# A change to a kernel

A Trainium2 kernel in raw Bass. Each change is traced through the code before it is run; then its result is given, and at the end why.

## The inputs

From the reference program:

~~~python
D_MODEL = 2048
BATCH = 1
SEQ = 256
DEPTH = 2
CHUNK = 64
Q_BLOCK = 128
MLA_HEADS = 8
MLA_Q_RANK = 512
MLA_KV_RANK = 512
MLA_NOPE = 128
MLA_ROPE = 64
MLA_V = 128
ROPE_THETA = 10000.0
GLA_HEADS = 4
GLA_DK = 128
GLA_DV = 256
GLA_GATE_RANK = 16
GLA_GATE_NORM = 16.0
SGU_BLOCK = 128
SGU_DFF = 2 * D_MODEL
SGU_HALF = SGU_DFF // 2
SGU_GROUPS = 16
SGU_GROUP_DIM = SGU_HALF // SGU_GROUPS
N_EXPERTS = 16
N_GROUPS = 4
EXPERTS_PER_GROUP = N_EXPERTS // N_GROUPS
GROUP_SCORE_K = 2
TOP_K = 2
D_EXPERT = 512
ALPHA = (2.0 * DEPTH) ** 0.25
BETA = (8.0 * DEPTH) ** -0.25
EPS = 1e-6
N_EVEN = (DEPTH + 1) // 2
N_ODD = DEPTH // 2
EVEN_WIDTHS = (MLA_Q_RANK, MLA_KV_RANK, MLA_ROPE,
               GLA_HEADS * GLA_DK, GLA_HEADS * GLA_DK, GLA_HEADS * GLA_DV,
               GLA_GATE_RANK, GLA_HEADS * GLA_DV)
EVEN_SPLITS = tuple(int(c) for c in np.cumsum(EVEN_WIDTHS)[:-1])
EVEN_IN = int(sum(EVEN_WIDTHS))
MIX_WIDTH = MLA_HEADS * MLA_V + GLA_HEADS * GLA_DV
~~~

The reference program's inputs, by name, type and shape:

~~~text
x: float32 [1, 256, 2048]
positions: int32 [1, 256]
ev_w_in: float32 [1, 2048, 4176]
ev_q_norm: float32 [1, 512]
ev_kv_norm: float32 [1, 512]
ev_w_uq: float32 [1, 512, 8, 192]
ev_w_ukv: float32 [1, 512, 8, 256]
ev_w_gk2: float32 [1, 16, 512]
ev_b_gk2: float32 [1, 512]
ev_gla_norm: float32 [1, 256]
ev_w_out: float32 [1, 2048, 2048]
od_w_in: float32 [1, 2048, 4096]
od_sgu_ln_g: float32 [1, 2048]
od_sgu_ln_b: float32 [1, 2048]
od_w_s: float32 [1, 16, 128, 128]
od_b_s: float32 [1, 16, 128]
od_w_out: float32 [1, 2048, 2048]
ln_mix_g: float32 [2, 2048]
ln_mix_b: float32 [2, 2048]
ln_ffn_g: float32 [2, 2048]
ln_ffn_b: float32 [2, 2048]
router_w: float32 [2048, 16]
router_b: float32 [16]
moe_w_gate: float32 [2, 16, 2048, 512]
moe_w_up: float32 [2, 16, 2048, 512]
moe_w_down: float32 [2, 16, 512, 2048]
~~~

## The kernel

This version passes the check below. Parts that the changes do not touch are left out, as marked.

~~~python
from contextlib import ExitStack
import numpy as np
import concourse.bass as bass
from concourse import mybir
ALU = mybir.AluOpType
ACT = mybir.ActivationFunctionType
AX_X = mybir.AxisListType.X
F32 = mybir.dt.float32
F32R = mybir.dt.float32r
I32 = mybir.dt.int32
P = 128
D = 2048
SEQ = 256
TT = SEQ // P
KT = D // P
NB = 512
NBLK = D // NB
# ... lines 18 to 27 left out
NEXP, NGRP, EPG, DEXP = 16, 4, 4, 512
CAP = 64
NQUAD = NEXP // 4
# ... lines 31 to 40 left out
RC = 32
# ... lines 42 to 47 left out
SB_MOE0 = SB_OUT0 + NBLK
SB_IN1 = SB_MOE0 + 3 * NEXP
SB_OUT1 = SB_IN1 + 8
SB_MOE1 = SB_OUT1 + NBLK
# ... lines 52 to 57 left out
def fills(Q):
    return 8 * Q + (8 if isinstance(Q, int) and Q > NQUAD + WIDE_Q else 0)
def outs(Q):
    return 4 * Q + (4 if isinstance(Q, int) and Q > NQUAD + WIDE_Q else 0)
def ring():
    seen, group, before = [0, 0, 0], [], []
    for sb in range(SB_END):
        if sb < SB_OUT0:
            g = sb % 2
        elif SB_MOE0 <= sb < SB_IN1:
            g = (sb - SB_MOE0) % 3
        elif sb >= SB_MOE1:
# ... lines 70 to 75 left out
        before.append(seen[g])
        seen[g] += 1
    return group, before
GROUP, LANDED = ring()
def landed_before(sb, j):
    moe = sum(SB_MOE0 <= k < SB_IN1 and GROUP[k] == GROUP[sb] for k in range(sb))
    return LANDED[sb] - (moe if j % 2 else 0)
# ... lines 83 to 89 stand in the diff
def dense(sb):
    return sb if sb < SB_MOE0 else sb - 3 * NEXP
POOL_BLOCK = SB_IN1
# ... lines 93 to 100 left out
for _n, _w in [("ident", P), ("lower", P), ("ones", P), ("suffix", P), ("chunk_of", 2), ("iota0", P),
               ("inv_freq", HALF), ("fold", NEXP), ("before", EPG * EPG), ("sixteen", NEXP), ("quarters", 2 * MORE), ("number", NEXP), ("late", NEXP)]:
    CONST[_n] = (_at, _at + _w)
    _at += _w
CW = _at
def constants():
# ... lines 107 to 111 left out
    put("ident", np.eye(P))
    put("lower", i[:, None] < i[None, :])
    put("ones", 1.0)
# ... lines 115 to 121 left out
    put("before", np.where(k[None, :] < k[:, None], 0.0, TINY).reshape(1, -1))
# ... lines 123 to 146 left out
FILL_AT = {(n, i): k for k, (n, i, _) in enumerate(FILLS)}
# ... lines 148 to 151 left out
def build(nc, A, out):
    with ExitStack() as ctx:
        def sem(name):
            return ctx.enter_context(nc.semaphore(name))
        at = [0]
        def sb(name, shape, dt=F32, offset=None):
            size = 4 * int(np.prod(shape[1:]))
            if offset is None:
                offset = at[0]
                at[0] += (size + 31) // 32 * 32
            return nc.alloc_sbuf_tensor_at(name, shape, dt, offset=base + offset)
# ... lines 163 to 168 left out
        X = sb("X", [P, TT, D])
        t_at = at[0]
        T_hi = sb("T_hi", [P, KT * SEQ], F32R)
        T_lo = sb("T_lo", [P, KT * SEQ], F32R)
        rows_at = at[0]
        rows = sb("rows", [P, NBLK, 2, NB])
        x0T = sb("x0T", [P, KT, SEQ], offset=rows_at)
        mix_rows = sb("mix_rows", [2 * NBLK, NB], offset=rows_at)
        const = sb("const", [P, CW])
        rw = sb("rw", [P, KT, RC])
        rbias = sb("rbias", [P, NEXP])
# ... lines 180 to 186 stand in the diff
        b_at = at[0]
        xT_hi = T_hi[:, :].rearrange("p (t s) -> p t s", t=KT)
        xT_lo = T_lo[:, :].rearrange("p (t s) -> p t s", t=KT)
        x_hi = T_hi[:, :].rearrange("p (a d) -> p a d", a=TT)
        x_lo = T_lo[:, :].rearrange("p (a d) -> p a d", a=TT)
        def cst(name, n=P):
            a, b = CONST[name]
            return const[0:n, a:b]
        ident = cst("ident")
# ... lines 196 to 257 left out
        rank = moe_buf("rank", [P, TT, NEXP])
# ... lines 259 to 262 left out
        hot = moe_buf("hot", [P, 4, NEXP])
# ... lines 264 to 266 left out
        mix_hi = moe_buf("mix_hi", [2 * NBLK, NB], F32R)
        mix_lo = moe_buf("mix_lo", [2 * NBLK, NB], F32R)
# ... lines 269 to 281 left out
        spare = [small[:, 58 + i:59 + i] for i in range(8)]
        bank = [ctx.enter_context(nc.psum_tensor(f"bank{i}", [P, NB], F32)) for i in range(8)]
        ident_in, const_in, rows_in, ws_in = sem("ident_in"), sem("const_in"), sem("rows_in"), sem("ws_in")
        xT_in = [sem(f"xT_in{q}") for q in range(4)]
        x_in = sem("x_in")
        out_stored = sem("out_stored")
        t_filled, t_high, t_low = sem("t_filled"), sem("t_high"), sem("t_low")
        gemm_out_a, gemm_out_v = sem("gemm_out_a"), sem("gemm_out_v")
        rows_used = sem("rows_used")
        ln_recip, ln_root, ln_shift, ln_scaled, x_ready = (sem(n) for n in ("ln_recip", "ln_root", "ln_shift",
                                                                              "ln_scaled", "x_ready"))
        r_filled, r_out, logits_out = sem("r_filled"), sem("r_out"), sem("logits_out")
        att_filled, att_out_a, att_out_v = sem("att_filled"), sem("att_out_a"), sem("att_out_v")
        bias_in = sem("bias_in")
        trig_ready, trig_done = sem("trig_ready"), sem("trig_done")
        kr_filled, lr_ready = sem("kr_filled"), sem("lr_ready")
        rms_sq, rms_rec, rms_root, c_normed, kr_rotated, ones_set = (sem(n) for n in (
            "rms_sq", "rms_rec", "rms_root", "c_normed", "kr_rotated", "ones_set"))
        z_soft, logg_ready, kdec_ready, go_silu, ob_sq, ob_rec, ob_root = (sem(n) for n in (
            "z_soft", "logg_ready", "kdec_ready", "go_silu", "ob_sq", "ob_rec", "ob_root"))
        qr_rotated, s_shifted, p_ready = (sem(n) for n in ("qr_rotated", "s_shifted", "p_ready"))
# ... lines 303 to 308 stand in the diff
        sgu_filled, sgu_out, wsT_copied, wsT_ready, v_ready, moe_over = (sem(n) for n in (
            "sgu_filled", "sgu_out", "wsT_copied", "wsT_ready", "v_ready", "moe_over"))
        chain_a, chain_v = sem("chain_a"), sem("chain_v")
        early_in = sem("early_in")
        landed = [[sem(f"landed{g}{j}") for j in range(4)] for g in range(3)]
        hi_done, lo_done_v, lo_done_p, used = sem("hi_done"), sem("lo_done_v"), sem("lo_done_p"), sem("used")
        place_r_ready, twice_ready, ident_ready = (sem(n) for n in ("place_r_ready", "twice_ready", "ident_ready"))
        xg_fill, xg_out_a, xg_out_v = sem("xg_fill"), sem("xg_out_a"), sem("xg_out_v")
        gu_out, turned = sem("gu_out"), sem("turned")
        silu_done, h_done = sem("silu_done"), sem("h_done")
        cur_ready, weight_ready, slots_filled, slots_out = (sem(n) for n in (
            "cur_ready", "weight_ready", "slots_filled", "slots_out"))
        y_hi_done, y_lo_done, scat_fill, acc_done = (sem(n) for n in ("y_hi_done", "y_lo_done", "scat_fill", "acc_done"))
        over_landed, over_pe, over_act, over_dve = ([sem(f"over{layer}_{n}") for layer in range(DEPTH)]
# ... lines 323 to 326 left out
        class Chain:
# ... lines 328 to 332 left out
            def wait(self):
                self.eng.wait_ge(self.s, self.n)
# ... lines 335 to 363 left out
        class Units:
# ... lines 365 to 378 left out
            def landed(self, q, pos):
# ... lines 380 to 382 left out
                before = LANDED[self.sb0 + s // 4] - (1 if s >= 10 and self.sb0 == SB_MOE1 else 0)
# ... lines 384 to 400 left out
        def _(sp):
# ... lines 402 to 408 left out
            sp.dma_start(const[:], A["const"]).then_inc(ident_in, 16)
# ... lines 410 to 441 left out
            def experts(layer):
                U = Units(layer)
                number = {}
                def body(q, first, last):
# ... lines 446 to 462 left out
                    def up_gate(pos, e):
                        for j in range(4):
                            fetch(pos + 2 * j, e, 0, j)
# ... lines 466 to 475 left out
            def overflow(layer):
                sp.wait_ge(flag_ready, layer + 1)
                many = sp.value_load(flag[0:1, layer:layer + 1])
                with sp.If(many > CAP):
                    sp.wait_ge(used, 4 * (SB_MOE0, SB_MOE1)[layer] + 12 * NEXP)
                    for r in range(1, ROUNDS):
                        with sp.Fori(0, NEXP) as e:
                            base = len(OVER_PE) * NEXP * (r - 1)
                            def two(before, src):
                                sp.wait_ge(over_pe[layer], len(OVER_PE) * e + (base + OVER_PE.index(before) + 1))
# ... lines 486 to 501 left out
            for k in range(TT * NBLK):
                n, a = k // TT, k % TT
                sp.wait_ge(x_ready, 3 * TT * NBLK + k + 1)
                sp.dma_start(out_v[:, a, n * NB:(n + 1) * NB], X[:, a, n * NB:(n + 1) * NB]).then_inc(out_stored, 16)
            sp.wait_ge(out_stored, 16 * TT * NBLK)
        @block.gpsimd
        def _(pool):
# ... lines 509 to 514 left out
            def load_mix(layer):
                for i, v in enumerate((A["ln_mix_g"], A["ln_mix_b"])):
                    pool.dma_start(mix_rows[i * NBLK:(i + 1) * NBLK, :],
                                   v[layer:layer + 1].rearrange("o (n c) -> (o n) c", n=NBLK)).then_inc(mix_in, 16)
# ... lines 519 to 555 left out
        def _(pe):
# ... lines 557 to 569 left out
            def gemm_unit(sb, pair, j, n=NB, low=None):
                if low is not None:
                    pe.wait_ge(lo_done_v, low)
# ... lines 573 to 742 left out
            for i in range(6):
                b = begin("pT", i)
                pe.wait_ge(p_ready, 1 if i < 2 else 2)
                for k in range(4):
# ... lines 747 to 751 left out
                    ins = pe.transpose(b[:, k * P:(k + 1) * P], src, ident)
# ... lines 753 to 765 left out
            def router_tokens(layer, q, a):
# ... lines 767 to 771 left out
                for c in range(4):
                    t = 4 * q + c
                    ins = pe.transpose(bank[4 + a][:, c * P:(c + 1) * P], X[:, a, t * P:(t + 1) * P], ident)
                ins.then_inc(r_filled, 1)
            def logits(layer, q):
                if q == 0:
                    pe.wait_ge(rw_scaled, layer + 1)
                pe.wait_ge(r_out, 8 * layer + 2 * q + 2)
                for c in range(4):
                    t = 4 * q + c
# ... lines 782 to 791 stand in the diff
                    if b >= 2:
                        pe.wait_ge(gemm_out_v, ev0 + 2 * (b - 1))
# ... lines 794 to 800 left out
            out_projection(0, SB_OUT0, IN0_FULL + 1, T_OUT0,
                           lambda a, t: H[:, a, (GV, 0)[t // 8] + t % 8 * P:(GV, 0)[t // 8] + t % 8 * P + P],
# ... lines 803 to 835 stand in the diff
                    dst = bank[0][:, 64 + 32 * a:64 + 32 * a + NEXP]
                    if a:
                        pe.matmul(dst, cst("ones"), sel[:, 0, :], start=True, stop=False)
# ... lines 839 to 845 stand in the diff
                    if down_rows is None:
                        pe.wait_ge(x_low, 8 * (Q // NQUAD) + 2 * (q // 2) + 2)
                    if q in (1, 2) and down_rows is not None:
                        pe.wait_ge(y_lo_done, down_rows + q - 1)
                    if q >= 3:
# ... lines 851 to 859 left out
            def gather_wide(Q, down_rows):
                for t in range(KT):
                    if t in (1, 2):
                        pe.wait_ge(y_lo_done, down_rows + t - 1)
# ... lines 864 to 872 left out
            def experts(layer):
                U = Units(layer)
                pe.wait_ge(place_r_ready, NQUAD * layer + 1)
                gather(NQUAD * layer, 4, range(4))
                def body(q, first, last):
                    Q = NQUAD * layer + q
# ... lines 879 to 901 left out
                    def turn(e):
                        E = 4 * Q + e
                        pe.wait_ge(gu_out, E + 1)
                        ge(pe, acc_done, 8 * (E - 1))
                        for c in range(4):
                            for h in range(2):
                                ins = pe.matmul(bank[6 + h][:, c * CAP:(c + 1) * CAP], gu_s[halves[h], c * P:(c + 1) * P],
                                                const[halves[h], halves[h]], start=True, stop=True)
                        if is_wide(layer, q, e):
                            for c in range(4):
                                ins = pe.matmul(bank[6][:, (4 + c) * CAP:(5 + c) * CAP], gu_x[:, c * P:(c + 1) * P],
                                                cst("quarters"), start=True, stop=True)
                        ins.then_inc(turned, 1)
# ... lines 915 to 932 left out
                    def up_gate(pos, e, after):
                        ge(pe, gu_out, 4 * Q + e)
                        wide = is_wide(layer, q, e)
                        for j in range(4):
                            if e == 0:
                                for s in (xg_out_a, xg_out_v):
                                    pe.wait_ge(s, outs(Q) + (8 if wide else j + 1))
                            two_units(pos + 2 * j, bank[0],
                                      lambda c: xg[:, 4 * j + c, e * CAP:(e + 1) * CAP], j == 0, j == 3, again=wide)
                            if wide and j % 2:
                                four_units(pos + 2 * j - 2, j)
                            after(j)
                    def down(pos, e, following, between=None):
                        E = 4 * Q + e
                        pe.wait_ge(h_done, E + 1)
                        for p in range(2):
                            ge(pe, y_lo_done, 2 * E + (0 if is_wide(layer, q, e - 1) else p - 1))
                            two_units(pos + 2 * p, bank[2 + p], lambda c: hT[e % 2][:, c, 0:CAP], True, True)
                            if p == 0 and following is not None:
                                turn(following)
                                slots(following)
                            if p == 0 and between:
                                between()
                    def down_wide(pos, e, following):
# ... lines 957 to 970 left out
                        turn(following)
                        slots(following)
                    def first_sums(e, following):
                        if following is not None:
                            pe.wait_ge(h_done, 4 * Q + following + 1)
                        if not is_wide(layer, q, e):
# ... lines 977 to 1003 stand in the diff
                    if not last:
                        pe.wait_ge(place_r_ready, Q + 2)
# ... lines 1006 to 1009 left out
                        else:
                            gather(Q + 1, 4, down_rows=2 * (4 * Q + 2) + 1)
# ... lines 1012 to 1020 left out
            def overflow(layer):
                P_, A_, V_ = over_pe[layer], over_act[layer], over_dve[layer]
                for r in range(1, ROUNDS):
                    with pe.Fori(0, NEXP) as e:
# ... lines 1025 to 1045 left out
                        def two_units(i, dst, cols, first, last):
# ... lines 1047 to 1081 left out
            first_block(SB_IN1, T_IN1, lambda a, t: X[:, a, t * P:(t + 1) * P],
                        lambda q, a: pe.wait_ge(x_ready, 8 + 2 * q + a + 1))
# ... lines 1084 to 1099 left out
            for b in range(2, 8):
                pe.wait_ge(gemm_out_a, IN0_FULL + 1 + 2 * (b - 1))
                gemm_block(SB_IN1 + b, b % 2)
                if b == 2:
                    pe.wait_ge(wsT_copied, 1)
                    pe.transpose(bank[4][:, 0:GROUPS], bs[:, :], const[0:GROUPS, 0:GROUPS]).then_inc(sgu_filled, 1)
# ... lines 1106 to 1116 left out
        def _(act):
            chain = Chain(act, chain_a)
            def split(sb, n=NB, js=range(4), h=None, count=None):
                for j in js:
                    if count is None:
                        h, before = GROUP[sb], landed_before(sb, j)
                    else:
                        before = count
                    act.wait_ge(landed[h][j], 16 * before + 16)
# ... lines 1126 to 1158 left out
            def out_blocks(layer, sb0):
                split(sb0 + 1)
                for b in range(1, NBLK):
# ... lines 1162 to 1164 left out
                    if b == 1:
                        act.copy(ident_r[:], ident).then_inc(ident_ready, 1)
# ... lines 1167 to 1214 left out
            for a in range(TT):
                b = filled("z", a)
                chain(act.activation(la[:, a, :], b[:], ACT.Abs))
                chain.wait()
                chain(act.activation(la[:, a, :], la[:, a, :], ACT.Exp, scale=-1.0))
                chain.wait()
# ... lines 1221 to 1237 left out
            for a in range(TT):
                v = H[:, a, GO:W_IN]
                act.activation(v, v, ACT.Silu).then_inc(go_silu, 1)
# ... lines 1241 to 1278 left out
            def tokens_out(Q, wide=False, qs=(0, 2, 4, 6)):
                for t in range(0, KT if wide else 0, 2):
                    act.wait_ge(xg_fill, fills(Q) + t + 1)
                    gained(xg[:, t, :].rearrange("p (e s) -> p e s", e=4),
                           bank[1 + t % 3][:].rearrange("p (e k s) -> p e k s", e=4, k=2)[:, :, 0, :], t)
                    gained(xg_x[:, t, :], bank[1 + t % 3][:, CAP:ALL], t).then_inc(xg_out_a, 1)
                for q in () if wide else qs:
                    act.wait_ge(xg_fill, fills(Q) + q + 1)
                    for c in range(2):
                        ins = gained(xg[:, 2 * q + c, :], bank[1 + q % 3][:, c * 4 * CAP:(c + 1) * 4 * CAP], 2 * q + c)
                    ins.then_inc(xg_out_a, 1)
            def experts(layer):
                U = Units(layer)
                def body(q, first, last):
                    Q = NQUAD * layer + q
                    def up_gate(pos, e):
                        act.wait_ge(used, U.used(q, pos + 7))
                        ge(act, turned, 4 * Q + e)
                        if is_wide(layer, q, e):
                            act.copy(gu_x[:], bank[1][:])
                        act.copy(gu_s[:], bank[0][:]).then_inc(gu_out, 1)
# ... lines 1300 to 1341 left out
                    if not last:
                        tokens_out(Q + 1, is_wide(layer, q, 4))
# ... lines 1344 to 1346 left out
            def overflow(layer):
                P_, A_ = over_pe[layer], over_act[layer]
                for r in range(1, ROUNDS):
                    with act.Fori(0, NEXP) as e:
# ... lines 1351 to 1362 left out
                        act.activation(gsil[:, :, 0:CAP], bank[6][:, 0:4 * CAP].rearrange("p (c s) -> p c s", c=4),
                                       ACT.Silu).then_inc(A_, 1)
# ... lines 1365 to 1367 left out
            def moe(layer):
                sb0 = (SB_MOE0, SB_MOE1)[layer]
                ln = (0, 3)[layer]
                def high(n):
                    for a in range(TT):
                        act.wait_ge(ln_scaled, TT * NBLK * ln + 2 * n + a + 1)
# ... lines 1374 to 1380 left out
                act.activation(spare[4 * layer + 1], ident[:, 0:1], ACT.Sigmoid)
                act.wait_ge(ln_shift, ln + 1)
                scaled(X, 0, 0)
                act.wait_ge(logits_ready, layer + 1)
                act.activation(route[:, 0], route[:, 11], ACT.Sigmoid).then_inc(sigm_done, 1)
                scaled(X, 0, 1)
# ... lines 1387 to 1399 stand in the diff
                with act.If(many > CAP):
                    act.wait_ge(scat_fill, 8 * NEXP * (layer + 1))
# ... lines 1402 to 1422 left out
            for b in range(2, NBLK):
# ... lines 1424 to 1430 left out
            for b in range(NBLK):
# ... lines 1432 to 1438 left out
        def _(dve):
            chain = Chain(dve, chain_v)
            def split(sb, n=NB, js=range(4), h=None):
                if h is None:
# ... lines 1443 to 1454 left out
            def first_block(sb, t0, done=0):
# ... lines 1456 to 1460 left out
                split(sb, js=[2, 3])
                for g in range(4, 8):
# ... lines 1463 to 1469 stand in the diff
                chain.wait()
# ... lines 1471 to 1476 stand in the diff
            def gained(k, x, signal, ms, after=lambda m: None):
                for i, m in enumerate([*ms, None]):
                    if m is not None:
                        v = x[:, m % TT, m // TT * NB:(m // TT + 1) * NB]
                        dve.wait_ge(ln_scaled, TT * NBLK * k + m + 1)
                        chain(dve.tensor_tensor(v, v, rows[:, m // TT, 0, :], ALU.mult))
                    if i:
                        p = ms[i - 1]
                        v = x[:, p % TT, p // TT * NB:(p // TT + 1) * NB]
                        dve.wait_ge(chain_v, chain.n - (0 if m is None else 1))
                        dve.tensor_tensor(v, v, rows[:, p // TT, 1, :], ALU.add).then_inc(signal, 1)
                        after(p)
            def layer_norm(k, x, signal, after=lambda m: None):
                moments(k)
                dve.wait_ge(rows_in, 32 * {1: 1, 2: 2, 4: 3}[k])
                gained(k, x, signal, range(TT * NBLK), after)
# ... lines 1493 to 1511 left out
            chain.wait()
            for a in range(TT):
                chain(dve.tensor_scalar(ropet[:, 2, a, :], cst("inv_freq"), posf[:, a:a + 1], None, ALU.mult))
            chain.wait()
            ang, sarg, carg, tmp = (ropet[:, i] for i in (2, 0, 1, 3))
            chain(dve.tensor_scalar(tmp, ang, 1.0 / (2 * np.pi), ROUND, ALU.mult, ALU.add))
            chain.wait()
            chain(dve.tensor_scalar(tmp, tmp, -ROUND, None, ALU.add))
            chain.wait()
            for i, part in enumerate((C2PI_A, C2PI_B, C2PI_C)):
                chain(dve.scalar_tensor_tensor(sarg, tmp, -part, sarg if i else ang, ALU.mult, ALU.add))
                chain.wait()
            def wrap(v):
                for limit, op, back in ((np.pi, ALU.is_gt, -2 * np.pi), (-np.pi, ALU.is_lt, 2 * np.pi)):
                    chain(dve.tensor_scalar(tmp, v, float(limit), float(back), op, ALU.mult))
                    chain.wait()
                    chain(dve.tensor_tensor(v, v, tmp, ALU.add))
                    chain.wait()
            wrap(sarg)
            chain(dve.tensor_scalar(carg, sarg, float(np.pi / 2), None, ALU.add))
            chain.wait()
# ... lines 1533 to 1539 left out
            chain.wait()
# ... lines 1541 to 1556 left out
            chain.wait()
# ... lines 1558 to 1581 left out
            for a in range(TT):
# ... lines 1583 to 1587 left out
                chain.wait()
                chain(dve.tensor_tensor(qrr[:, a, :, 0:HALF], rtmp[:, 0], rtmp[:, 1], ALU.subtract))
                chain.wait()
                chain(dve.tensor_tensor(rtmp[:, 0], q2, cos, ALU.mult))
                out_(dve.tensor_tensor(rtmp[:, 1], q1, sin, ALU.mult))
                chain.wait()
# ... lines 1594 to 1618 left out
            for a in range(TT):
# ... lines 1620 to 1622 left out
                chain.wait()
# ... lines 1624 to 1634 left out
            for a, S in enumerate((S0, S1)):
# ... lines 1636 to 1638 left out
                chain.wait()
                mx = att[:, 40 + HEADS * a:40 + HEADS * (a + 1)]
                chain(dve.tensor_reduce(mx, S[:], AX_X, ALU.max))
                chain.wait()
                dve.tensor_tensor(S[:], S[:], mx.unsqueeze(2).to_broadcast([P, HEADS, keys]), ALU.subtract) \
                    .then_inc(s_shifted, 1)
            for a, S in enumerate((S0, S1)):
                dve.wait_ge(p_ready, a + 1)
                chain(dve.tensor_reduce(att[:, 56 + HEADS * a:56 + HEADS * (a + 1)], S[:], AX_X, ALU.add))
            chain.wait()
            chain(dve.reciprocal(att[:, 72:88], att[:, 56:72]))
            chain.wait()
# ... lines 1651 to 1657 left out
                                       b[:].rearrange("p (h d) -> p h d", h=4),
                                       r.unsqueeze(2).to_broadcast([P, 4, VD]), ALU.mult))
            def scale_router(layer):
# ... lines 1661 to 1666 stand in the diff
                        split(sb0 + b + 1, js=[0, 1, 2])
                    dve.wait_ge(used, 4 * (sb0 + b) + 4)
                    for a in range(TT):
# ... lines 1670 to 1672 left out
                    if b + 1 < NBLK:
# ... lines 1674 to 1677 left out
                    if b == 1:
                        layer = 0 if sb0 == SB_OUT0 else 1
                        dve.wait_ge(mix_high, layer + 1)
                        dve.tensor_tensor(mix_lo[:, :], mix_rows[:, :], mix_hi[:, :], ALU.subtract).then_inc(mix_low, 1)
# ... lines 1682 to 1685 left out
            def low(layer, n):
                for a in range(TT):
                    v = slice(n * NB, (n + 1) * NB)
                    dve.wait_ge(x_high, 8 * layer + 2 * n + a + 1)
                    dve.tensor_tensor(x_lo[:, a, v], X[:, a, v], x_hi[:, a, v], ALU.subtract).then_inc(x_low, 1)
            def finished(layer, n):
                for i, op in enumerate((ALU.mult, ALU.add)):
                    dve.wait_ge(mix_spread, 2 * NBLK * layer + 2 * n + i + 1)
                    if i:
                        chain.wait()
                        dve.wait_ge(mix_gained, NBLK * layer + n + 1)
                    for a in range(TT):
                        v = X[:, a, n * NB:(n + 1) * NB]
                        ins = dve.tensor_tensor(v, v, bank[mix_bank(2 * n + i)][:], op)
                        if i:
                            ins.then_inc(x_ready, 1)
                        elif a:
                            ins.then_inc(mix_gained, 1)
                        else:
                            chain(ins)
            def route_tokens(layer):
                def step(ins):
                    chain(ins)
                    chain.wait()
                score, biased, sel, r12, r13 = (route[:, i] for i in (0, 1, 15, 12, 13))
# ... lines 1711 to 1717 left out
                def ranked(x, n, ranks):
                    d = pairs[:, 0:n * EPG * EPG].rearrange("p (n i j) -> p n i j", n=n, i=EPG)
                    step(dve.tensor_tensor(d, x.unsqueeze(2).to_broadcast([P, n, EPG, EPG]),
                                           x.unsqueeze(3).to_broadcast([P, n, EPG, EPG]), ALU.subtract))
                    step(dve.tensor_tensor(d, d, cst("before").rearrange("p (i j) -> p i j", i=EPG).unsqueeze(1)
# ... lines 1723 to 1733 stand in the diff
                                                   rsum[:, NEXP:2 * NEXP], ALU.mult, ALU.add))
                chain.wait()
                dve.wait_ge(logits_done, 2 * layer + 2)
# ... lines 1737 to 1739 left out
                ins.then_inc(logits_ready, 1)
# ... lines 1741 to 1745 left out
                step(dve.tensor_reduce(sums, inside, AX_X, ALU.add))
                ranked(sums.rearrange("p (a g) -> p a g", a=TT), TT, group_order.rearrange("p (a g) -> p a g", a=TT))
                step(dve.tensor_scalar(order, group_order, 0.0, None, ALU.is_equal))
                dve.tensor_tensor(sel.rearrange("p a (g e) -> p (a g) e", e=EPG), first_two,
                                  order.unsqueeze(2).to_broadcast([P, TT * NGRP, EPG]), ALU.mult).then_inc(sel_ready, 1)
                low(layer, 0)
                dve.wait_ge(sel_ready, layer + 1)
                step(dve.tensor_scalar(r13, sel, -FAR, FAR, ALU.mult, ALU.add))
                dve.wait_ge(rank_done, layer + 1)
                got = bank[0][:, 64:128].rearrange("p (a e) -> p a e", a=TT)[:, :, 0:NEXP]
                dve.tensor_tensor(rank[:, :, 0:NEXP], got, r13, ALU.add).then_inc(rank_ready, 1)
# ... lines 1757 to 1774 stand in the diff
                step(dve.tensor_tensor(comb[:, :, 0:NEXP], r12, one[1].to_broadcast([P, TT, NEXP]), ALU.mult))
            def one_hot(ranks, wide=False, ks=(0, 1)):
                for k in ks:
                    done = (place_r_ready, twice_ready)[k]
                    for a in range(TT):
                        if wide and k:
                            dve.tensor_scalar(place_r[:, a, 0, k, :], cst("iota0")[:, CAP:2 * CAP], ranks[:, a, 0:1], None,
                                              ALU.is_equal)
                        n = 1 if wide and k else 0
                        ins = dve.tensor_tensor(
                            place_r[:, a, n:4, k, :], cst("iota0")[:, 0:CAP].unsqueeze(1).to_broadcast([P, 4 - n, CAP]),
                            ranks[:, a, n:4].unsqueeze(2).to_broadcast([P, 4 - n, CAP]), ALU.is_equal)
                    ins.then_inc(done, 1)
            def counts(layer):
# ... lines 1789 to 1802 stand in the diff
                    step(dve.tensor_tensor(work, work, cst("sixteen"), ALU.mult))
                    step(dve.tensor_reduce(number, work, AX_X, ALU.max))
# ... lines 1805 to 1808 left out
                    step(dve.scalar_tensor_tensor(work, onehot, swap, cst("number"), ALU.mult, ALU.add))
                    step(dve.tensor_copy(number_of[:], work))
                    step(dve.tensor_copy(number_of[:, WIDE:WIDE + 1], number))
                    step(dve.scalar_tensor_tensor(left, onehot, -float(MORE), cnt, ALU.mult, ALU.add))
                    one_of = onehot.unsqueeze(1).to_broadcast([P, TT, NEXP])
                    rest = others.unsqueeze(1).to_broadcast([P, TT, NEXP])
                    for x, y in ((rank, rank_o), (comb, comb_o)):
# ... lines 1816 to 1818 left out
                        step(dve.tensor_tensor(r12, x[:], one_of, ALU.mult))
                        step(dve.tensor_reduce(y[:, :, WIDE:WIDE + 1], r12, AX_X, ALU.add))
# ... lines 1821 to 1825 left out
                    step(dve.tensor_tensor(rank[:], rank[:], r13, ALU.add))
                    count = left
                step(dve.tensor_reduce(flagf[:, layer:layer + 1], count, AX_X, ALU.max))
# ... lines 1829 to 1831 left out
            def tokens_out(Q, wide=False, qs=(1, 3, 5, 7)):
                for t in range(1, KT if wide else 0, 2):
                    dve.wait_ge(xg_fill, fills(Q) + t + 1)
                    mixed(xg[:, t, :].rearrange("p (e s) -> p e s", e=4),
                          bank[1 + t % 3][:].rearrange("p (e k s) -> p e k s", e=4, k=2)[:, :, 0, :], t)
                    mixed(xg_x[:, t, :], bank[1 + t % 3][:, CAP:ALL], t).then_inc(xg_out_v, 1)
                for q in () if wide else qs:
                    dve.wait_ge(xg_fill, fills(Q) + q + 1)
                    for c in range(2):
                        ins = mixed(xg[:, 2 * q + c, :], bank[1 + q % 3][:, c * 4 * CAP:(c + 1) * 4 * CAP], 2 * q + c)
                    ins.then_inc(xg_out_v, 1)
            def experts(layer):
                def body(q, first, last):
                    Q = NQUAD * layer + q
                    def weights():
                        ge(dve, acc_done, 8 * (4 * Q))
# ... lines 1848 to 1853 stand in the diff
                        dve.wait_ge(cur_ready, (NQUAD - 1) * layer + q + 1)
                        one_hot(cur, is_wide(layer, q, 4))
                    def product(e):
# ... lines 1857 to 1893 left out
                    def down(e, following, more=False):
                        y_out(e, 0)
                        if following is not None:
                            product(following)
                        if more:
                            places()
                        y_out(e, 1)
# ... lines 1901 to 1906 stand in the diff
                            add(e - 2, 1)
                        if e == 1:
                            weights()
                        if is_wide(layer, q, e - 1):
                            down_wide(e - 1, e)
                            continue
# ... lines 1913 to 1915 left out
                    if not last:
                        tokens_out(Q + 1, is_wide(layer, q, 4))
# ... lines 1918 to 1928 left out
            def overflow(layer):
                P_, A_, V_ = over_pe[layer], over_act[layer], over_dve[layer]
                for r in range(1, ROUNDS):
                    with dve.Fori(0, NEXP) as e:
                        def after(s, steps, name):
                            dve.wait_ge(s, len(steps) * e + (len(steps) * NEXP * (r - 1) + steps.index(name) + 1))
                        dve.tensor_scalar(cur[:, :, 0:1], rank[:, :, bass.ds(e, 1)], -float(r * CAP), None, ALU.add) \
                            .then_inc(V_, 1)
                        after(V_, OVER_DVE, "ranked")
                        for a in range(TT):
                            for k in range(2):
                                ins = dve.tensor_scalar(place_r[:, a, 0, k, :], cst("iota0")[:, 0:CAP], cur[:, a, 0:1],
# ... lines 1941 to 1960 left out
            def moe(layer):
# ... lines 1962 to 1966 left out
                with dve.If(many > CAP):
# ... lines 1968 to 1974 left out
                    dve.wait_ge(over_dve[layer], steps + TT * NBLK)
# ... lines 1976 to 2061 left out
~~~

## The check

Each version is built for the chip and then run in the instruction-level simulator with its race detector on. The run must end, and the outputs must be finite and agree with the reference within bounds. A version can fail by a data race, a semaphore race, a deadlock, NaN or inf, wrong values, a read of memory that it has not written, or a refusal by the build. The simulator fills memory that was never written with NaN and refuses most reads of bytes that still belong to an earlier tile. The race detector takes semaphore waits and drains, with what follows from them, as order. Queue order serves between TensorE's matmuls and transposes, except in the row-tile case below; on another engine it does not order a compute instruction's write after an earlier compute instruction's read, whatever the distance. It also counts as data races, when nothing orders them, two engines on one PSUM bank and 32-partition quadrant, reads included; two matmuls from different row tiles of one tiling mode into one bank and quadrant; and two Pool instructions in which different Q7 cores both read or both write the same 16 partitions, the cores being counted from each operand's start partition. A wait on an engine's compute instruction covers its earlier compute instructions. Most reads of SBUF or PSUM bytes last written under another tensor's name are refused, padding included.

## Change 1, to the kernel above

~~~diff
--- before.py
+++ after.py
@@ -83,7 +83,7 @@
 def sum_bank(a, h, final=None):
     return 4 + 2 * a + h if final is None else ((0, 1, 4, 5), (6, 7, 0, 1))[final][2 * a + h]
 def mix_bank(k):
-    return (5, 7, 6)[k % 3]
+    return (6, 4, 5, 7, 4, 5, 4, 5)[k]
 def freed_by(sb):
     return max(k for k in range(sb) if GROUP[k] == GROUP[sb]
                or GROUP[sb] == 2 and not (SB_MOE0 <= k < SB_IN1 or k >= SB_MOE1))
@@ -180,7 +180,7 @@
         gains = sb("gains", [P, 2, 4])
         gnorm = sb("gnorm", [P, GDV])
         gb = sb("gb", [P, KT, 2])
-        rsum = sb("rsum", [P, 2 * NEXP])
+        rwsum = sb("rwsum", [P, 2 * NEXP])
         small = sb("small", [P, 160])
         flag = sb("flag", [P, DEPTH], I32)
         flagf = sb("flagf", [P, DEPTH])
@@ -303,6 +303,7 @@
         x_high, x_low = sem("x_high"), sem("x_low")
         logits_done, sigm_done, sel_ready, rank_done, counted, rank_ready, flag_ready = (sem(n) for n in (
             "logits_done", "sigm_done", "sel_ready", "rank_done", "counted", "rank_ready", "flag_ready"))
+        rw_summed = sem("rw_summed")
         rw_scaled, rsum_filled, logits_ready = sem("rw_scaled"), sem("rsum_filled"), sem("logits_ready")
         mix_in, mix_scaled, mix_high, mix_low, mix_spread, mix_gained = (sem(n) for n in (
             "mix_in", "mix_scaled", "mix_high", "mix_low", "mix_spread", "mix_gained"))
@@ -782,10 +783,13 @@
                     ins = pe.matmul(bank[7][RC * c:RC * c + RC, 0:SEQ], rw[:, t, :], rt[:, q % 2, c, :],
                                     start=q == 0, stop=q == 3)
                 return ins
-            def router_sums(ts):
-                for t in ts:
-                    ins = pe.matmul(bank[6][:, 0:2 * NEXP], cst("ones"), rw[:, t, :], start=t == 0, stop=t == KT - 1)
-                return ins
+            def router_sums(layer):
+                pe.wait_ge(rw_summed, layer + 1)
+                pe.matmul(bank[0][:, 160:160 + 2 * NEXP], cst("ones"), rwsum[:], start=True, stop=True) \
+                    .then_inc(rsum_filled, 1)
+            def keep_warm(n):
+                for _ in range(n):
+                    pe.matmul(bank[1][:], cst("ones"), const[:, 0:NB], start=True, stop=True)
             def out_projection(layer, sb0, ev0, t0, src, ready, after_first=lambda: None):
                 first_block(sb0, t0, src, ready, after_first)
                 for b in range(1, NBLK):
@@ -803,33 +807,32 @@
                            lambda q, a: emptied("o", 3 if q >= 2 else 0))
             def spread(layer, ks):
                 for k in ks:
-                    n, i = (k - 3) // 2, (k - 3) % 2
-                    if k >= 3 and i == 0:
-                        pe.wait_ge(mix_gained, NBLK * layer + n + 1)
-                    elif k >= 3:
-                        pe.wait_ge(x_ready, 16 * layer + 2 * n + 2)
+                    before = {4: 1, 5: 2, 6: 4, 7: 5}.get(k)
+                    if before is not None and before % 2 == 0:
+                        pe.wait_ge(mix_gained, NBLK * layer + before // 2 + 1)
+                    elif before is not None:
+                        pe.wait_ge(x_ready, 16 * layer + before + 1)
                     r = NBLK * (k % 2) + k // 2
                     row = ident_r[0:2 * NBLK, r:r + 1].to_broadcast([2 * NBLK, P])
                     dst = bank[mix_bank(k)][:]
                     pe.matmul(dst, row, mix_hi[:, :], start=True, stop=False)
                     pe.matmul(dst, row, mix_lo[:, :], start=False, stop=True).then_inc(mix_spread, 1)
             def route_tokens(layer):
-                router_sums(range(0, KT // 2))
+                pe.wait_ge(mix_low, layer + 1)
+                pe.wait_ge(ident_ready, layer + 1)
+                spread(layer, (0,))
                 for a in range(TT):
                     router_tokens(layer, 3, a)
-                router_sums(range(KT // 2, 3 * KT // 4))
+                router_sums(layer)
                 logits(layer, 3).then_inc(logits_done, 1)
-                router_sums(range(3 * KT // 4, KT)).then_inc(rsum_filled, 1)
+                spread(layer, (1,))
                 pe.wait_ge(logits_out, layer + 1)
                 for a in range(TT):
                     ins = pe.matmul(bank[0][:, a * NEXP:(a + 1) * NEXP], logitsT[:, a * P:(a + 1) * P], cst("fold"),
                                     start=True, stop=True)
                 ins.then_inc(logits_done, 1)
-                pe.wait_ge(mix_low, layer + 1)
-                pe.wait_ge(ident_ready, layer + 1)
-                spread(layer, (0, 1))
-                pe.wait_ge(logits_ready, layer + 1)
-                spread(layer, (2,))
+                spread(layer, (2, 3))
+                keep_warm(3)
                 pe.wait_ge(sel_ready, layer + 1)
                 sel = route[:, 15]
                 for a in range(TT):
@@ -839,7 +842,7 @@
                     ins = pe.matmul(dst, cst("lower"), sel[:, a, :], start=a == 0, stop=True)
                 ins.then_inc(rank_done, 1)
                 for a in range(TT):
-                    ins = pe.matmul(bank[4][:, 0:NEXP], cst("ones"), sel[:, a, :], start=a == 0, stop=a == 1)
+                    ins = pe.matmul(bank[0][:, 128:128 + NEXP], cst("ones"), sel[:, a, :], start=a == 0, stop=a == 1)
                 ins.then_inc(counted, 1)
             def gather(Q, n, qs=range(8), down_rows=None):
                 for q in qs:
@@ -977,27 +980,29 @@
                             pe.wait_ge(slots_out, 4 * Q + e + 1)
                             scatter(e, 0)
                     def rest_of_gather(j):
-                        if j == 0:
-                            spread(layer, (3,))
-                        elif j == 1:
-                            spread(layer, (4, 5))
+                        if j == 1:
                             gather(Q, 4, range(4, 8))
-                            spread(layer, (6,))
                         elif j == 2:
                             pe.wait_ge(xg_out_a, outs(Q) + 4)
                             pe.wait_ge(xg_out_v, outs(Q) + 4)
                             pe.wait_ge(ident_ready, layer + 1)
                             slots(0)
-                            spread(layer, (7,))
+                    def rest_of_rows(j):
+                        if j == 1:
+                            spread(layer, (6, 7))
                     def second_sums(e):
                         return lambda j: scatter(e, 1) if j == 0 else None
                     for e in range(4):
                         if e == 0 and first:
                             up_gate(0, 0, rest_of_gather)
+                            pe.wait_ge(mix_gained, NBLK * layer + 1)
+                            pe.wait_ge(x_ready, 16 * layer + 4)
+                            turn(0)
+                            spread(layer, (4, 5))
+                            continue
+                        up_gate(12 * e, e, rest_of_rows if first and e == 1 else second_sums(e - 2))
+                        if first and e == 1:
                             pe.wait_ge(x_ready, 16 * layer + 8)
-                            turn(0)
-                            continue
-                        up_gate(12 * e, e, (lambda j: None) if first and e == 1 else second_sums(e - 2))
                         (down_wide if is_wide(layer, q, e - 1) else down)(12 * e + 8, e - 1, e)
                         if e < 3:
                             first_sums(e - 1, e)
@@ -1387,13 +1392,13 @@
                 high(0)
                 scale(1)
                 high(1)
-                tokens_out(NQUAD * layer, qs=(0,))
                 scale(2)
                 high(2)
-                tokens_out(NQUAD * layer, qs=(2,))
+                tokens_out(NQUAD * layer, qs=(0,))
                 scale(3)
                 high(3)
-                tokens_out(NQUAD * layer, qs=(4, 6))
+                tokens_out(NQUAD * layer, qs=(2, 4, 6))
+                act.activation(spare[4 * layer + 2], ident[:, 0:1], ACT.Silu)
                 experts(layer)
                 act.wait_ge(flag_ready, layer + 1)
                 many = act.value_load(flag[0:1, layer:layer + 1])
@@ -1463,7 +1468,7 @@
                     transposed(t0, g)
             def block_stats(x, a, n):
                 chain(dve.bn_stats(stats[:, a, n, :], x[:, a, n * NB:(n + 1) * NB]))
-            def moments(k):
+            def moments(k, between=lambda: None):
                 chain.wait()
                 for a in range(TT):
                     chain(dve.bn_aggr(meanvar[:, a, :], stats[:, a].rearrange("p n s -> p (n s)")))
@@ -1471,6 +1476,7 @@
                 chain(dve.tensor_scalar(inv_var, meanvar[:, :, 1], EPS, None, ALU.add))
                 chain.wait()
                 dve.reciprocal(inv_var, inv_var).then_inc(ln_recip, 1)
+                between()
                 dve.wait_ge(ln_root, k + 1)
                 dve.scalar_tensor_tensor(shift, meanvar[:, :, 0], -1.0, rstd, ALU.mult, ALU.mult) \
                     .then_inc(ln_shift, 1)
@@ -1661,6 +1667,8 @@
                 dve.wait_ge(const_in, 16 * (7 + 2 * layer))
                 v = rw[:, :, :].rearrange("p t (k e) -> p t k e", k=2)
                 dve.tensor_tensor(v, v, gb[:, :, :].unsqueeze(3).to_broadcast([P, KT, 2, NEXP]), ALU.mult).then_inc(rw_scaled, 1)
+                dve.wait_ge(rw_scaled, layer + 1)
+                dve.tensor_reduce(rwsum[:], rw[:, :, :].rearrange("p t c -> p c t"), AX_X, ALU.add).then_inc(rw_summed, 1)
             def out_projection(sb0, ev0):
                 for b in range(NBLK):
                     if b + 1 < NBLK:
@@ -1723,11 +1731,14 @@
                                            .to_broadcast([P, n, EPG, EPG]), ALU.is_ge))
                     step(dve.tensor_reduce(ranks, d, AX_X, ALU.add))
                 k = (0, 3)[layer]
-                moments(k)
+                rsum = r12.rearrange("p a e -> p (a e)")
+                def take_sums():
+                    dve.wait_ge(rsum_filled, layer + 1)
+                    chain(dve.tensor_copy(rsum, bank[0][:, 160:160 + 2 * NEXP]))
+                moments(k, take_sums)
                 dve.wait_ge(logits_done, 2 * layer + 1)
                 dve.tensor_copy(logitsT[:, :], bank[7][:, 0:SEQ]).then_inc(logits_out, 1)
-                dve.wait_ge(rsum_filled, layer + 1)
-                step(dve.tensor_copy(rsum[:], bank[6][:, 0:2 * NEXP]))
+                chain.wait()
                 dve.wait_ge(ln_shift, k + 1)
                 for a in range(TT):
                     chain(dve.scalar_tensor_tensor(route[:, 14, a, :], rsum[:, 0:NEXP], shift[:, a:a + 1],
@@ -1757,18 +1768,18 @@
                 dve.wait_ge(rank_ready, layer + 1)
                 one_hot(rank[:, :, 0:4], ks=(0,))
                 Q = NQUAD * layer
+                dve.wait_ge(counted, layer + 1)
+                step(dve.tensor_copy(hot[:, 0], bank[0][:, 128:128 + NEXP]))
                 low(layer, 1)
                 tokens_out(Q, qs=(1,))
                 low(layer, 2)
+                low(layer, 3)
                 tokens_out(Q, qs=(3,))
-                low(layer, 3)
                 finished(layer, 0)
+                tokens_out(Q, qs=(5,))
+                one_hot(rank[:, :, 0:4], ks=(1,))
+                tokens_out(Q, qs=(7,))
                 finished(layer, 1)
-                tokens_out(Q, qs=(5, 7))
-                one_hot(rank[:, :, 0:4], ks=(1,))
-                finished(layer, 2)
-                finished(layer, 3)
-                dve.wait_ge(x_ready, 16 * layer + 8)
                 step(dve.tensor_tensor(r12, score, sel, ALU.mult))
                 step(dve.tensor_reduce(one[0], r12, AX_X, ALU.add))
                 step(dve.reciprocal(one[1], one[0]))
@@ -1789,14 +1800,12 @@
                 def step(ins):
                     chain(ins)
                     chain.wait()
-                dve.wait_ge(counted, layer + 1)
-                count = bank[4][:, 0:NEXP]
+                count = hot[:, 0]
                 if layer:
                     cnt, work, left, onehot = (hot[:, i] for i in range(4))
                     best, number, swap = (route[:, 9, 0, i:i + 1] for i in range(3))
                     r12, r13, m, m2 = route[:, 12], route[:, 13], route[:, 9, :, 8:9], route[:, 9, :, 9:10]
                     others = route[:, 8, 0, :]
-                    step(dve.tensor_copy(cnt, count))
                     step(dve.scalar_tensor_tensor(work, cnt, 1.0, cst("late"), ALU.add, ALU.mult))
                     step(dve.tensor_reduce(best, work, AX_X, ALU.max))
                     step(dve.tensor_scalar(work, work, best, None, ALU.is_equal))
@@ -1848,6 +1857,8 @@
                         src = (comb, comb_o)[layer][:, :, bass.ds(4 * q, 4)] if layer == 0 or not first else comb[:, :, 0:4]
                         dve.tensor_copy(weight[:], src.rearrange("p a e -> p e a")).then_inc(weight_ready, 1)
                         dve.wait_ge(weight_ready, Q + 1)
+                        if first:
+                            dve.wait_ge(x_ready, 16 * layer + 8)
                     def places():
                         dve.wait_ge(slots_filled, 4 * Q + 4)
                         dve.tensor_copy(cur[:], (rank, rank_o)[layer][:, :, bass.ds(4 * q + 4, 4)]).then_inc(cur_ready, 1)
@@ -1901,6 +1912,8 @@
                     for e in range(4):
                         if e == 0 and first:
                             product(0)
+                            finished(layer, 2)
+                            finished(layer, 3)
                             counts(layer)
                             continue
                         if not (first and e == 1):
~~~

### Trace

1. The hunks in order.
 - `mix_bank` becomes a table of eight: banks 6, 4, 5, 7, 4, 5, 4, 5.
 - SBUF `rsum` becomes `rwsum`, the same 32 floats.
 - Semaphore `rw_summed` is added.
 - `router_sums` is one matmul into bank 0, columns 160:192. `keep_warm` writes bank 1.
 - `spread` and `route_tokens` on TensorE are reordered, with new reuse waits.
 - The expert counts move from bank 4 to bank 0, columns 128:144.
 - `rest_of_gather`, `rest_of_rows` and the e = 0 and e = 1 paths move spreads 4 to 7.
 - ScalarE reorders `tokens_out` and adds a dummy Silu into `spare[4 * layer + 2]`.
 - VectorE: `moments` gets a hook; `scale_router` fills `rwsum`; `rsum` becomes a view of `r12`; counts are copied to `hot[:, 0]`; `finished` and `one_hot` move; an `x_ready` wait moves into `weights`.

2. Spread reuse. Bank 4 carries k = 1, 4, 6; bank 5 carries k = 2, 5, 7; banks 6 and 7 carry k = 0 and 3. `finished(n)` reads k = 2n, then raises `mix_gained` to 4·layer+n+1; it reads k = 2n+1 and raises `x_ready` by two. For k = 4, `before` is 1, so the wait is `x_ready >= 16 * layer + 2`, after the read of k = 1. For k = 5, before is 2: `mix_gained >= 4 * layer + 2`. For k = 6, before is 4: `mix_gained` +3. For k = 7, before is 5: `x_ready` +6. Each wait covers the bank's previous reader.

3. First spreads. k = 0 goes to bank 6, where the old `router_sums` wrote at the same place. k = 1 goes to bank 4 after `logits(layer, 3)`, whose `pe.wait_ge(r_out, 8 * layer + 2 * q + 2)` is r_out 8·layer+8 and covers the evacuation of both transpose banks 4 and 5. k = 2 (bank 5) follows. k = 3 takes bank 7, which held the logits; `pe.wait_ge(logits_out, layer + 1)` precedes it and VectorE's copy from bank 7 carries that increment. These close. `turn(0)` overwrites banks 6 and 7 after `mix_gained` 4·layer+1 (k = 0 read) and `x_ready` 16·layer+4 (k = 3 read), which closes too.

4. Router sums. `rwsum` is written by a VectorE reduce after `dve.wait_ge(rw_scaled, layer + 1)`, and TensorE waits `rw_summed`. Layer 1's rewrite comes after VectorE waited `rsum_filled` in layer 0. Summing rw over t first and then over partitions with `ones` gives the former sum. The view of `r12` has 2·16 = 32 floats, matching 2·NEXP.

5. Does the fold matmul into bank 0, columns 0:32, meet VectorE's read of columns 160:192? VectorE issues `take_sums`' copy before the copy that increments `logits_out`. TensorE waits `logits_out` before the fold, and a wait on an engine's compute instruction covers its earlier compute instructions. No overlap here. The logits read of bank 0 precedes `sel_ready`, on which TensorE waits before the rank matmuls.

6. Counts in bank 0. TensorE's lines are:
 `ins = pe.matmul(dst, cst("lower"), sel[:, a, :], start=a == 0, stop=True)`, `ins.then_inc(rank_done, 1)`, then at once `pe.matmul(bank[0][:, 128:128 + NEXP], cst("ones"), sel[:, a, :], start=a == 0, stop=a == 1)` for a = 0, 1, with `counted`.
 VectorE's lines are `dve.wait_ge(rank_done, layer + 1)`, `got = bank[0][:, 64:128]...`, and `dve.tensor_tensor(rank[:, :, 0:NEXP], got, r13, ALU.add).then_inc(rank_ready, 1)`. Only afterwards, past the `rank_ready` wait and `one_hot`, comes `dve.wait_ge(counted, layer + 1)`.
 Is the rank read ordered against the counts matmuls? With layer = 0, rank_done = 1 releases the read, and at that value TensorE still has two writes to bank 0 to issue. Nothing makes TensorE wait on `rank_ready`, and VectorE has not waited on `counted`.

7. Do disjoint columns help? Columns 64:128 and 128:144 belong to the same 512-float bank, and both accesses span all four quadrants. The Trainium skill's PSUM page says a TensorE write beside a VectorE read in one bank and quadrant collides even at disjoint columns, and asks for guarding by bank and quadrant. The old code put the counts in bank 4, so this pair is new. The intervening `low(layer, 0)` and r13 step on VectorE give time but no semaphore edge. The suspicion stands: an unordered pair in each layer.

8. Values of that bank. The first counts matmul clears has_written bits over bank 0, but no data, and no rank sum is open by then, so the numbers would survive on an orderly schedule.

9. `keep_warm(3)` writes bank 1 three times, before `gather` in TensorE order; the gather's first use of bank 1 overwrites it. Its last reader before is in unprinted lines of the projection; the verdict does not need it.

10. Progress. VectorE reaches `finished(layer, 0)` and `finished(layer, 1)` with k = 0 to 3 already issued before the gather. `finished(layer, 2)` sits after `product(0)` and needs k = 4, 5, issued after `turn(0)`. `finished(layer, 3)` needs k = 6, 7 from `rest_of_rows(1)`, inside `up_gate` of e = 1. Whether those weight units depend on VectorE there lies in left-out lines. No cycle shows in the printed ones.

11. `hot[:, 0]` is copied after `counted` and followed by `step`'s wait; layer 1 takes it as `cnt`, so the dropped copy is not missed. `weights()` still has an `x_ready` 16·layer+8 wait.

12. Weighing. Spread reuse, router sums and counts values hold on the printed lines. The pair in step 6 lacks any semaphore order, is on one bank and quadrant, and is reached in layer 0 before the experts run. A detector that takes semaphore waits and drains, with what follows from them, as order is expected to report it as a data race, whatever the timing. That is the forecast.

Verdict before the run: it fails with a data race (chance of passing: 6 in 100).

### Result

The version failed with a data race.

~~~text
PsumBankConflict: PSUM bank conflict (core 0): DVE READ(bank0) and the earlier PE WRITE(bank0) both use PSUM bank 0, partitions 0-31, and nothing orders them: the earlier instruction is PE instruction #1555 and engine DVE is only synchronized with PE instructions through #1553.
Prior Instruction I-3150 :  PE Matmult out=[dt.float32@bank0_set+128:[[512, 128], [1, 16]]] in=[dt.float32@route_113_set+496:[[512, 128], [1, 16]], dt.float32@const_59_set+256:[[818, 128], [1, 128]]] start_tensor_calc=False stop_tensor_calc=True tile_size=(128, 128) tile_position=(0, 0)  update:S[counted]++1
Current Instruction I-11417 : DVE TensorTensor wait:S[rank_done]>=1 out=[dt.float32@rank_114_set:[[32, 128], [1, 32]]] in=[dt.float32@bank0_set+64:[[512, 128], [32, 2], [1, 16]], dt.float32@route_113_set+416:[[512, 128], [1, 32]]] op=AluOpType.add  update:S[rank_ready]++1
~~~

## Trying a fix

Step 6 found it: DVE's `got` read, released by `rank_done` (PE through #1553), meets PE #1555, the last `counted` matmul, in bank 0. The repair must wait on `counted` before the read; making PE wait for `rank_ready` would also do, but stalls PE.

~~~diff
--- before.py
+++ after.py
@@ -1764,4 +1764,5 @@
                 step(dve.tensor_scalar(r13, sel, -FAR, FAR, ALU.mult, ALU.add))
                 dve.wait_ge(rank_done, layer + 1)
+                dve.wait_ge(counted, layer + 1)
                 got = bank[0][:, 64:128].rearrange("p (a e) -> p a e", a=TT)[:, :, 0:NEXP]
                 dve.tensor_tensor(rank[:, :, 0:NEXP], got, r13, ALU.add).then_inc(rank_ready, 1)
~~~

Both counts matmuls now precede the rank read in either layer, and they need only `sel_ready`, already raised, so no cycle arises. PE's next write to bank 0 is in `up_gate`, after `xg_out_v`, which follows the copy to `hot`. The matmuls clear bits, not the rank data. What remains is a fault that the first one hid: the left-out bank of `slots`, or the last reader of bank 1 before `keep_warm`. Passing is more likely than not. Chance of passing: 80 in 100.

The patched version passed the check.

The run confirms that the added wait cures the reported pair and that the check meets no second fault behind it; the patched version was not run on a chip. The rank read gives up its overlap with the counts matmuls. The waits on `rank_done` and, before the copy to `hot`, on `counted` are now redundant. The forecast's doubts about `slots` and `keep_warm` were guesses at left-out lines; this run shows no fault there.

## Why change 1 failed

The deciding rule comes from the check's text and the Trainium skill's PSUM page: two engines on one bank and quadrant conflict, disjoint columns included. Before the change the same read and matmuls stood, but the counts lay in `bank[4][:, 0:NEXP]`, another bank. By that page a chip is harmed when the accesses overlap: PSUM_COLLISION and mostly wrong data for the reader. This overlap is not run there.

The trace in hindsight. The forecast was right, and by the real cause: step 6 found that the order is missing, and step 7 gave the bank and quadrant rule.

Step 11 is false in "still has": the `x_ready` wait in `weights()` is added by this change, having stood in VectorE's `route_tokens` before.

Steps 3 (who empties banks 4 and 5), 4 (when layer 1 refills `rwsum`), 5 (the logits read of bank 0) and 9 (bank 1's last reader) rested on left-out lines, and step 10 left progress open. The failing run stopped in layer 0 and could not settle them for both layers; the patched version keeps these lines, and its run ended with no fault reported.

To carry over. When a change packs another matmul result into free columns of a PSUM bank, check every other engine's read or write of that bank in the quadrants that the matmul writes: a semaphore raised on an earlier matmul does not cover matmuls issued after it.
